# A change to a kernel

A Trainium2 kernel in raw Bass. Each change is traced through the code before it is run; then its result is given, and at the end why.

## The inputs

From the reference program:

~~~python
D_MODEL = 1024
BATCH = 1
SEQ = 128
DEPTH = 1
DEC_BATCH = 1
DEC_SEQ = 1024
PAST_LEN = 256
GRID_W = 64
GLA_HEADS = 4
GLA_DV = (D_MODEL // 2) // GLA_HEADS
GLA_DK = GLA_DV // 2
GLA_GATE_RANK = 16
GLA_GATE_NORM = 16.0
GLA_CHUNK = 64
HEAD_DIM = 64
ATT_HEADS = (D_MODEL // 2) // HEAD_DIM
KV_HEADS = ATT_HEADS // 4
Q_BLOCK = 128
ROPE_THETA = 10000.0
ROPE_AXIS_PAIRS = HEAD_DIM // 4
N_EXPERTS = 32
TOP_K = 4
EXPERT_FF = D_MODEL
SWIGLU_LIMIT = 7.0
SWIGLU_ALPHA = 1.702
RMS_EPS = 1e-6
SPLIT_SIZES = (GLA_HEADS * GLA_DK, GLA_HEADS * GLA_DK, GLA_HEADS * GLA_DV, GLA_HEADS * GLA_DV,
               GLA_GATE_RANK, GLA_GATE_RANK,
               ATT_HEADS * HEAD_DIM, KV_HEADS * HEAD_DIM, KV_HEADS * HEAD_DIM)
D_IN = sum(SPLIT_SIZES)
D_MIX = GLA_HEADS * GLA_DV + ATT_HEADS * HEAD_DIM
kernel_name = "hybrid_gla_gqa_moe_diffusion_step"
~~~

The reference program's inputs, by name, type and shape:

~~~text
x_prompt: float32 [1, 128, 1024]
x_sample: float32 [1, 1024, 1024]
c: float32 [1, 1024]
cache_k: float32 [1, 1, 256, 2, 64]
cache_v: float32 [1, 1, 256, 2, 64]
state_gla_fwd: float32 [1, 1, 4, 64, 128]
state_gla_bwd: float32 [1, 1, 4, 64, 128]
c_ctx: float32 [1024]
w_ada: float32 [1, 1024, 6144]
b_ada: float32 [1, 6144]
norm_mix: float32 [1, 1024]
w_in: float32 [1, 1024, 2336]
w_gate_f: float32 [1, 16, 256]
b_gate_f: float32 [1, 256]
w_gate_b: float32 [1, 16, 256]
b_gate_b: float32 [1, 256]
gla_norm: float32 [1, 128]
q_norm: float32 [1, 64]
k_norm: float32 [1, 64]
w_out: float32 [1, 1024, 1024]
norm_ffn: float32 [1, 1024]
w_router: float32 [1, 1024, 32]
b_router: float32 [1, 32]
w_gu: float32 [1, 32, 1024, 2048]
b_gu: float32 [1, 32, 2048]
w_down: float32 [1, 32, 1024, 1024]
b_down: float32 [1, 32, 1024]
final_norm: float32 [1024]
~~~

## The kernel

This version passes the check below. Parts that the changes do not touch are left out, as marked.

~~~python
import concourse.bass as bass
from concourse import mybir
from contextlib import ExitStack, contextmanager
P = 128
class Chain:
    def __init__(self, eng, sem):
        self.eng, self.sem, self.base, self.n = eng, sem, 0, 0
    def start(self, base=0):
        self.base, self.n = base, 0
    def link(self, ins):
        ins.then_inc(self.sem, 1)
        self.n += 1
        self.eng.wait_ge(self.sem, self.base + self.n)
def trunk_kernel(nc, t_in, t_out):
    F32, I32, U32 = mybir.dt.float32, mybir.dt.int32, mybir.dt.uint32
    ALU, ACT, AX = mybir.AluOpType, mybir.ActivationFunctionType, mybir.AxisListType
    ds = bass.ds
    DM = t_in["x_sample"].shape[2]
    KT = DM // P
# ... lines 20 to 24 left out
    NH, GH, DV = 8, 4, P
# ... lines 26 to 28 left out
    NE = t_in["w_router"].shape[2]
    TOPK = 4
    FF = t_in["w_down"].shape[2]
# ... lines 32 to 37 left out
    CHUNKS = 6
    RAW_SLOTS = 4
    HI_AHEAD, LO_AHEAD = 4, 3
    MAX_TILES = TOK * TOPK // P + NE
    hid = lambda name, shape, dt=F32: nc.dram_tensor(name, shape, dt, kind="Internal").ap()
    mod_d = hid("mod_rows", (2, 6, DM))
    x1_d = hid("x_after_mixing", (TOK, DM))
    h2_d = hid("expert_inputs", (TOK + PADS, DM))
    moe_d = hid("expert_sums", (TOK + PADS, DM))
    list_d = hid("expert_lists", (NE * LISTW, 2), I32)
# ... lines 48 to 56 left out
    with ctx:
# ... lines 58 to 61 left out
        def sem(name):
            if name not in sems:
                sems[name] = nc.alloc_semaphore(name=name)
            return sems[name]
# ... lines 66 to 77 left out
        def ar(at, n, rows=P, r0=0):
            assert at + n <= W
            return AR[r0:r0 + rows, at:at + n]
# ... lines 81 to 86 left out
        kaT = ar(18432, TOK + NC * P)
        va = r3(ar(19840, (NT + NC) * P), NT + NC)
        lrT = ar(21248, TOK, 2 * RANK)
        w_in = r3(ar(22400, KT * DIN), KT)
        xs = [ar(41088 + DM * i, DM) for i in range(2)]
        hT = [ar(43136 + DM * i, DM) for i in range(2)]
        mA = [ar(45184, DM), ar(46208, DM)]
        mAc = [ar(21248, DM), ar(44160, DM)]
        xjunk = ar(47232, H).bitcast(mybir.dt.bfloat16)
        sq = ar(47744, 640)
        qks = ar(48384, 512)
        sg = ar(48896, 512)
        qn = ar(49408, 640)
        qw = ar(50048, 640)
# ... lines 101 to 109 stand in the diff
            so[0] += n
            return small[0:rows, so[0] - n:so[0]]
        RING_A = [r3(ar(4608 + 4096 * i, 4096), KT) for i in range(3)]
        crow = ar(0, P, 2 * KT)
        scT = ar(52936, 2 * KT)
        sgc = ar(144, 2 * KT)
        brow = ar(512, 2048, 2)
        mrow = ar(2560, 2048, 2)
        nrow = ar(16896, DM, 2)
        D = ar(22400, 4 * TOK).rearrange("p (d q t) -> p d q t", d=2, q=2)
        RING_B = [r3(ar(27008 + 4096 * i, 4096), KT) for i in range(3)]
        ab = [ar(41088 + TOK * i, TOK) for i in range(2)]
        lg = [ar(43392 + TOK * i, TOK) for i in range(2)]
        pre = ar(45696, TOK)
# ... lines 124 to 131 left out
        S = r3(ar(36224, H), 4)
        St = r3(ar(36736, H), 4)
        seen = ar(37248, H).bitcast(I32)
# ... lines 135 to 141 left out
        on = ar(44672, H)
# ... lines 143 to 147 left out
        w_out = r3(ar(27008, KT * DM), KT)
        mE = [[ar(3 * DM * c + DM * i, DM) for i in range(3)] for c in range(2)]
        xr = ar(41472, DM)
        mixs = ar(42496, DM)
        x1 = ar(43520, DM)
        h2 = ar(44544, DM)
        mixT = ar(45568, DM)
        h2T = ar(46592, DM)
        junkE = ar(47616, H).bitcast(mybir.dt.bfloat16)
        w_rt = r3(ar(48128, KT * NE), KT)
        zeros = ar(49984, DM)
        spares = r3(ar(51072, TOPK * NE), TOPK)
        BF = mybir.dt.bfloat16
        raw = [ar(at, 4096) for at in (13824, 17920, 22016, 9728)]
        parts = [ar(26112 + 4096 * i, 4096).bitcast(BF) for i in range(CHUNKS)]
        w_hi, w_lo = [w[:, 0:4096] for w in parts], [w[:, 4096:8192] for w in parts]
        xg, xT, gw, uw, actT, yo = (ar(DM * i, DM) for i in range(6))
        act = uw
        xT_hi, xT_lo = xT.bitcast(BF)[:, 0:DM], xT.bitcast(BF)[:, DM:2 * DM]
# ... lines 167 to 172 stand in the diff
        fn = ar(6 * DM, DM)
        yf = [ar(7 * DM + DM * i, DM) for i in range(2)]
        WG = ar(51072, 2 * 2 * P, 2 * RANK).rearrange("p (d c) -> p d c", d=2)
        upper = ar(52680, P)
        ones = ar(52808, P)
        negh = sm(10)
        ss, msq, rstd = sm(1), sm(1), sm(1)
        ssq, vq, rq = sm(10), sm(10), sm(10)
        so4, vo4, ro4 = sm(4), sm(4), sm(4)
        vecs = sm(3 * 4 * NT).rearrange("p (k u g) -> p k u g", k=3, u=4)
        bgate = sm(4)
        mx, nmx, rs, rrs = sm(8), sm(8), sm(8), sm(8)
        top8, idxf, exg, gates = sm(8), sm(8), sm(4), sm(4)
        top8i = sm(8).bitcast(U32)
# ... lines 187 to 189 left out
        logit, brt, picked, pickedsum, place, expert, spare = (sm(NE) for _ in range(7))
        tokid = sm(NT)
        cnti, ntl, tstartf = sm(NE).bitcast(I32), sm(NE), sm(NE)
        tstart = sm(NE + 1).bitcast(I32)
        tlast = sm(NE).bitcast(I32)
        listed, held, current = sm(2).bitcast(I32), sm(2), sm(2)
# ... lines 196 to 200 left out
        def wait(eng, sem_, value):
            eng.wait_ge(sem_, value)
            if not isinstance(value, int):
                eng.wait_ge(sem("ident_in"), 16)
        def settle(eng, steps):
            eng.sem_inc(sem(steps), 1)
        with stage("const_set norms_in pads_out modc_in modl_in w_in_in x_in0 x_in1 rope_in1") as block:
            @block.sync
            def _(sp):
                sp.dma_start(crow[0:KT, :], t_in["c"][0].rearrange("(j p) -> j p", p=P)).then_inc(sem("cond_in"), 16)
                sp.dma_start(crow[KT:2 * KT, :], t_in["c_ctx"].rearrange("(j p) -> j p", p=P)).then_inc(sem("cond_in"), 16)
                sp.dma_start(ident, t_in["ident"]).then_inc(sem("ident_in"), 16)
# ... lines 213 to 226 left out
            def _(act):
# ... lines 228 to 234 left out
                act.dma_start(gn, spread(t_in["gla_norm"][0])).then_inc(sem("norms_in"), 16)
# ... lines 236 to 264 left out
            def _(pe):
                pe.wait_ge(sem("cond_in"), 32)
                pe.wait_ge(sem("ident_in"), 16)
                nc.tensor.transpose(bank(7, 2 * KT), crow, ident[0:2 * KT, 0:2 * KT]).then_inc(sem("condT_made"), 1)
# ... lines 269 to 275 left out
        with stage("const_set pads_out") as block:
            def tiles(eng, body):
                body(0, 0, 1, False)
                with eng.Fori(0, NS // 2) as i:
                    body(i * 2 + 1, 1, i + 1, True)
                    body(i * 2 + 2, 0, i + 2, True)
            @block.sync
            def _(sp):
                def load(g, slot, src_tile):
                    wait(sp, sem("x_transposed"), g - 1)
                    sp.dma_start(xs[slot], x_lat[ds(src_tile * P, P), :]).then_inc(sem(f"x_in{slot}"), 16)
                    wait(sp, sem("rotated"), g - 1)
                    sp.dma_start(rope[slot], t_in["rope"][ds(src_tile * P, P), :]).then_inc(sem(f"rope_in{slot}"), 16)
# ... lines 289 to 292 left out
                with sp.Fori(0, NS // 2 - 1) as i:
                    load(i * 2 + 2, 0, i * 2 + 1)
                    load(i * 2 + 3, 1, i * 2 + 2)
                load(NS, 0, NS - 1)
# ... lines 297 to 299 left out
            def _(act):
                act.wait_ge(sem("x_in0"), 16)
                nc.scalar.activation(xjunk, xs[0], ACT.Square, accum_out=ss).then_inc(sem("x_squared"), 1)
                def body(g, b, n, latent):
                    nb, nn = 1 - b, (n if b == 0 else n + 1)
                    wait(act, sem(f"x_in{nb}"), nn * 16)
                    wait(act, sem("x_normed"), g + 1)
                    nc.scalar.activation(xjunk, xs[nb], ACT.Square, accum_out=ss).then_inc(sem("x_squared"), 1)
                    wait(act, sem("proj_qb"), g + 1)
                    wait(act, sem("rotated"), g)
                    nc.scalar.activation(sq[:, 0:H], bank(2), ACT.Square).then_inc(sem("qb_squared"), 1)
                    wait(act, sem("proj_kv"), g + 1)
                    wait(act, sem("lr_transposed"), g)
                    nc.scalar.activation(lrs, bank(3, 32), ACT.Copy).then_inc(sem("lr_staged"), 1)
                    nc.scalar.activation(va[:, ds(g, 1), :], bank(3, P, 32 + P).unsqueeze(1), ACT.Copy).then_inc(sem("va_kept"), 1)
                    nc.scalar.activation(sq[:, H:H + P], bank(3, P, 32), ACT.Square).then_inc(sem("kb_squared"), 1)
                    wait(act, sem("x_transposed"), g + 2)
                    wait(act, sem("proj_ga"), g)
                    nc.scalar.activation(hT[nb], PS[:, 0:DM], ACT.Copy).then_inc(sem("hT_ready"), 1)
                    wait(act, sem("proj_qk"), g + 1)
                    wait(act, sem("qk_transposed"), g)
                    nc.scalar.activation(qks, bank(4), ACT.Copy).then_inc(sem("qk_staged"), 1)
                    wait(act, sem("qk_transposed"), g + 1)
                    nc.scalar.activation(qkT[:, :, ds(g * P, P)], r3(bank(7), 4), ACT.Copy).then_inc(sem("qkT_kept"), 1)
                    wait(act, sem("proj_ga"), g + 1)
                    wait(act, sem("ga_kept"), g)
                    nc.scalar.activation(sg, bank(6), ACT.Sigmoid).then_inc(sem("ga_sig"), 1)
                    wait(act, sem("lr_transposed"), g + 1)
                    nc.scalar.activation(kaT[:, ds(g * P, P)], bank(7, P), ACT.Copy)
                    nc.scalar.activation(lrT[:, ds(g * P, P)], PS[0:32, 7 * H + P:7 * H + 2 * P], ACT.Copy).then_inc(sem("lrT_kept"), 1)
                act.wait_ge(sem("x_transposed"), 1)
                nc.scalar.activation(hT[0], PS[:, 0:DM], ACT.Copy).then_inc(sem("hT_ready"), 1)
                tiles(act, body)
            @block.gpsimd
            def _(pool):
# ... lines 335 to 340 left out
                def body(g, b, n, latent):
                    norm_x(g + 2)
                    wait(pool, sem("qk_mean"), g + 1)
                    nc.gpsimd.tensor_tensor(rq, vq, negh, ALU.pow).then_inc(sem("qk_rstd"), 1)
                    wait(pool, sem("qk_scaled"), g + 1)
                    wait(pool, sem("rotated"), g)
                    for lo, m, half in ((0, NH, 0), (H, NKV, 1)):
                        nc.gpsimd.tensor_tensor(r3(qw[:, lo:lo + m * HD], m), r3(qn[:, lo:lo + m * HD], m),
                                                nw[:, half * HD:half * HD + HD].unsqueeze(1).broadcast_to([P, m, HD]),
                                                ALU.mult).then_inc(sem("qk_weighted"), 1)
                    if latent:
                        wait(pool, sem("qk_weighted"), g * 2 + 2)
                        wait(pool, sem(f"rope_in{b}"), (n if b else n - 1) * 16)
                        S2 = rope[b][:, HD:2 * HD]
                        pairs = lambda ap, o: ap.rearrange("p (h c two) -> p h c two", h=NH + NKV, two=2)[:, :, :, o]
                        for o in range(2):
                            nc.gpsimd.tensor_tensor(pairs(qn, o), pairs(qw, 1 - o),
                                                    S2.rearrange("p (c two) -> p c two", two=2)[:, :, o].unsqueeze(1)
                                                    .broadcast_to([P, NH + NKV, HD // 2]),
                                                    ALU.mult).then_inc(sem("swapped"), 1)
                    wait(pool, sem("ga_kept"), g + 1)
                    gg = ga_all[:, ds(g, 1), :].rearrange("p a (h c) -> p (a h) c", h=GH)
                    nc.gpsimd.tensor_tensor(gg, gg, gn.unsqueeze(1).broadcast_to([P, GH, DV]), ALU.mult).then_inc(sem("ga_done"), 1)
                tiles(pool, body)
            @block.vector
            def _(dve):
# ... lines 367 to 370 left out
                def norm_x(g, slot, nload, mods):
                    wait(dve, sem("x_squared"), g + 1)
                    nc.vector.tensor_scalar(msq, ss, 1.0 / DM, EPS, ALU.mult, ALU.add).then_inc(sem("x_mean"), 1)
# ... lines 374 to 379 left out
                def body(g, b, n, latent):
                    own.start(g * 3 if latent else 1)
                    norm_x(g + 1, 1 - b, None, mA)
                    wait(dve, sem("kb_squared"), g + 1)
                    own.link(nc.vector.tensor_reduce(ssq, r3(sq, NH + NKV), AX.X, ALU.add))
                    nc.vector.tensor_scalar(vq, ssq, 1.0 / HD, EPS, ALU.mult, ALU.add).then_inc(sem("qk_mean"), 1)
                    wait(dve, sem("qk_rstd"), g + 1)
                    nc.vector.tensor_tensor(r3(qn[:, 0:H], NH), r3(bank(2), NH), bc(rq[:, 0:NH], HD), ALU.mult).then_inc(sem("q_scaled"), 1)
                    nc.vector.tensor_tensor(r3(qn[:, H:H + P], NKV), r3(bank(3, P, 32), NKV), bc(rq[:, NH:NH + NKV], HD),
                                            ALU.mult).then_inc(sem("qk_scaled"), 1)
                    if latent:
                        C2 = rope[b][:, 0:HD]
                        wait(dve, sem("qk_weighted"), g * 2 + 2)
                        wait(dve, sem(f"rope_in{b}"), (n if b else n - 1) * 16)
                        own.link(nc.vector.tensor_tensor(r3(sq, NH + NKV), r3(qw, NH + NKV),
                                                         C2.unsqueeze(1).broadcast_to([P, NH + NKV, HD]), ALU.mult))
                        wait(dve, sem("swapped"), g * 2)
                        wait(dve, sem("lr_transposed"), g)
                        dve.wait_ge(sem("out_kv"), 32)
                        nc.vector.tensor_tensor(by_head(qr, "r v"), by_head(sq, "v r"), by_head(qn, "v r"), ALU.add)
                        nc.vector.tensor_tensor(qr[:, H:H + P], sq[:, H:H + P], qn[:, H:H + P], ALU.add).then_inc(sem("rotated"), 1)
                    else:
                        dve.wait_ge(sem("qk_weighted"), 2)
                        nc.vector.tensor_copy(by_head(qr, "r v"), by_head(qw, "v r"))
                        nc.vector.tensor_copy(qr[:, H:H + P], qw[:, H:H + P]).then_inc(sem("rotated"), 1)
                    wait(dve, sem("qa_transposed"), g + 1)
                    nc.vector.tensor_copy(qaT[:, :, ds(g * P, P)], r3(bank(7), 4)).then_inc(sem("qaT_kept"), 1)
                    wait(dve, sem("proj_va"), g + 1)
                    nc.vector.tensor_copy(v_all[:, ds(g, 1), :], bank(5).unsqueeze(1)).then_inc(sem("v_kept"), 1)
                    wait(dve, sem("ga_sig"), g + 1)
                    nc.vector.tensor_tensor(ga_all[:, ds(g, 1), :], bank(6).unsqueeze(1), sg.unsqueeze(1), ALU.mult).then_inc(sem("ga_kept"), 1)
                tiles(dve, body)
            @block.tensor
            def _(pe):
                def x_transpose(g, slot):
                    wait(pe, sem("x_normed"), g + 1)
                    wait(pe, sem("hT_ready"), g)
                    for j in range(KT):
                        last = nc.tensor.transpose(PS[:, j * P:(j + 1) * P], xs[slot][:, j * P:(j + 1) * P], ident)
# ... lines 419 to 427 left out
                def body(g, b, n, latent):
                    wait(pe, sem("hT_ready"), g + 1)
                    wait(pe, sem("qk_scaled"), g)
                    project(b, 2, 0, C_QB, H, "proj_qb")
                    project(b, 3, 0, C_LR, 32, None)
                    project(b, 3, 32, C_KB, 2 * P, "proj_kv")
                    x_transpose(g + 1, 1 - b)
                    wait(pe, sem("qk_staged"), g)
                    project(b, 4, 0, 0, H, "proj_qk")
                    wait(pe, sem("rotated"), g + 1)
                    wait(pe, sem("lrT_kept"), g)
                    for r in range(4):
                        last = nc.tensor.transpose(bank(7, P, r * P), qr[:, r * P:(r + 1) * P], ident)
                    last.then_inc(sem("qa_transposed"), 1)
                    wait(pe, sem("v_kept"), g)
                    project(b, 5, 0, 512, H, "proj_va")
                    wait(pe, sem("qk_staged"), g + 1)
                    wait(pe, sem("qaT_kept"), g + 1)
                    for r in range(4):
                        last = nc.tensor.transpose(bank(7, P, r * P), qks[:, r * P:(r + 1) * P], ident)
                    last.then_inc(sem("qk_transposed"), 1)
                    wait(pe, sem("ga_kept"), g)
                    project(b, 6, 0, 1024, H, "proj_ga")
                    wait(pe, sem("lr_staged"), g + 1)
                    wait(pe, sem("qkT_kept"), g + 1)
                    nc.tensor.transpose(bank(7, P), qr[:, H:H + P], ident)
                    nc.tensor.transpose(PS[0:32, 7 * H + P:7 * H + 2 * P], lrs, ident).then_inc(sem("lr_transposed"), 1)
                tiles(pe, body)
        NADA = 8
        with stage("pads_out state_in vecs_ready seen_in") as block:
            @block.sync
            def _(sp):
# ... lines 460 to 462 left out
                for d, name in enumerate(("b_gate_f", "b_gate_b")):
# ... lines 464 to 477 left out
                sp.dma_start(seen, t_in["seen"]).then_inc(sem("seen_in"), 16)
                for d, name in enumerate(("state_gla_fwd", "state_gla_bwd")):
# ... lines 480 to 483 left out
            def _(act):
                own = Chain(act, sem("own_b1_act"))
                act.wait_ge(sem("gate_b_in"), 64)
                for u in range(4):
# ... lines 488 to 492 left out
                    nc.scalar.activation(r3(a, 3), z, ACT.Abs, bias=bgate[:, u:u + 1]).then_inc(sem("abs_made"), 1)
                    act.wait_ge(sem("abs_made"), u + 1)
                    own.link(nc.scalar.activation(a, a, ACT.Exp, scale=-1.0))
                    nc.scalar.activation(a, a, ACT.Ln, bias=1.0).then_inc(sem("ln_made"), 1)
# ... lines 497 to 579 left out
        with stage("pads_out seen_in") as block:
# ... lines 581 to 586 left out
            def _(sp):
                sp.wait_ge(sem("added"), 1)
                for d, name in enumerate(("new_sf", "new_sb")):
# ... lines 590 to 594 left out
            def _(act):
# ... lines 596 to 602 left out
                with act.Fori(0, NT - 1) as g:
# ... lines 604 to 608 left out
            def _(pool):
# ... lines 610 to 613 left out
                with pool.Fori(0, NS) as i:
                    wait(pool, sem("stepped"), i)
                    for d, g in enumerate((i + 1, NS - i)):
# ... lines 617 to 624 left out
            def _(dve):
# ... lines 626 to 640 left out
                with dve.Fori(0, NT - 1) as g:
# ... lines 642 to 646 left out
                with dve.Fori(0, NS) as i:
                    own.start(i)
                    for d, g in enumerate((i + 1, NS - i)):
# ... lines 650 to 653 left out
                    for d, g in enumerate((i + 1, NS - i)):
# ... lines 655 to 660 left out
            def _(pe):
                def turn(g):
                    wait(pe, sem("kf_made"), g + 1)
                    wait(pe, sem("kTM_made"), g)
                    for u in range(4):
                        last = nc.tensor.transpose(bank(0, P, u * P), kf[:, u * P:(u + 1) * P], ident)
                    last.then_inc(sem("kf_transposed"), 1)
                def add(g):
                    wait(pe, sem("kTM_made"), g + 1)
                    wait(pe, sem("added"), g)
                    for u in range(4):
                        q = u % 2
                        last = nc.tensor.matmul(bank(1 + u // 2, 2 * P, q * 2 * P), kTM[:, u * P:(u + 1) * P],
                                                v_all[:, ds(g, 1), q * 2 * DV:(q + 1) * 2 * DV].rearrange("p o c -> p (o c)"),
# ... lines 675 to 677 left out
                with pe.Fori(0, NT - 1) as g:
# ... lines 679 to 681 left out
        with stage("pads_out") as block:
            @block.scalar
            def _(act):
# ... lines 685 to 695 left out
                with act.Fori(0, NT - 1) as g:
# ... lines 697 to 700 left out
            def _(pool):
                for half in range(2):
                    nc.gpsimd.memset(sc[half], 0.0).then_inc(sem("sc_cleared"), 1)
                with pool.Fori(0, NT) as g:
# ... lines 705 to 707 left out
            def _(dve):
# ... lines 709 to 723 left out
                def gated(g):
# ... lines 725 to 728 left out
                    nc.vector.tensor_scalar(vo4, so4, 1.0 / DV, EPS, ALU.mult, ALU.add).then_inc(sem("o_mean"), 1)
# ... lines 730 to 737 left out
                with dve.Fori(0, NT - 1) as g:
# ... lines 739 to 743 left out
            def _(pe):
# ... lines 745 to 753 left out
                def mix(g):
                    wait(pe, sem("gla_done"), g)
                    wait(pe, sem("gla_masked"), g * 2 + 2)
                    for q in range(2):
# ... lines 758 to 762 left out
                        for half in range(2):
                            h = 2 * q + half
                            for d in range(2):
                                u = 2 * d + q
                                last = nc.tensor.matmul(bank(2 + q, P, half * P), sc[half][:, u * P:(u + 1) * P],
                                                        v_all[:, ds(g, 1), h * DV:(h + 1) * DV].rearrange("p o c -> p (o c)"),
# ... lines 769 to 771 left out
                with pe.Fori(0, NT - 1) as g:
# ... lines 773 to 775 left out
        SCALE = float(HD) ** -0.5
# ... lines 777 to 779 left out
        with stage("pads_out mE_in w_out_in") as block:
            @block.sync
            def _(sp):
# ... lines 783 to 785 left out
                for c in range(2):
                    for i, r in enumerate((2, 4, 3)):
# ... lines 788 to 791 left out
            def _(pool):
# ... lines 793 to 798 left out
                with pool.Fori(2, NT) as g:
# ... lines 800 to 804 left out
            def _(act):
# ... lines 806 to 812 left out
                nc.scalar.activation(pr[0], PS[:, 0:KEYS], ACT.Exp, bias=nmx[:, 0:1], scale=SCALE,
                                     accum_out=rs[:, 0:1]).then_inc(sem("exp_made"), 1)
                with act.Fori(0, NS) as t:
                    for hh in range(NH):
# ... lines 817 to 821 left out
                        nc.scalar.activation(pr[nx % 2], PS[:, (nx % 2) * 3 * H:(nx % 2) * 3 * H + KEYS], ACT.Exp,
                                             bias=nmx[:, nx:nx + 1], scale=SCALE, accum_out=rs[:, nx:nx + 1]).then_inc(sem("exp_made"), 1)
            @block.vector
            def _(dve):
# ... lines 826 to 840 left out
                with dve.Fori(0, NS) as t:
# ... lines 842 to 858 left out
            def _(pe):
                pe.wait_ge(sem("cache_in"), 16 * 2 * NC)
                for a in range(NC):
                    last = nc.tensor.transpose(bank(7, P, a * P), kc[:, a, :], ident)
# ... lines 863 to 869 left out
                for hh in range(NH):
                    last = nc.tensor.transpose(PS[:, 2 * H + hh * P:2 * H + (hh + 1) * P], pr[0][:, hh * P:(hh + 1) * P], ident)
# ... lines 872 to 892 left out
                with pe.Fori(0, NS) as t:
                    for hh in range(NH):
# ... lines 895 to 897 left out
                        def turn(k0, k1):
                            for k in range(k0, k1):
                                last = nc.tensor.transpose(bank(6, P, (k - k0) * P), pr[hh % 2][:, k * P:(k + 1) * P], ident)
# ... lines 901 to 911 left out
                        for k in range(NS + NC):
                            if k == 8:
                                wait(pe, sem("pT_rest"), n * 2 + 2)
                            last = nc.tensor.matmul(bank(7, P, hh % RG * P), pT[hh % 2][:, k * P:(k + 1) * P], va[:, 1 + k, :], start=(k == 0), stop=(k == NS + NC - 1))
                        last.then_inc(sem("mixed"), 1)
        w_gu_v = t_in["w_gu"][0].rearrange("e (j p) n -> e p j n", p=P)
        w_dn_v = t_in["w_down"][0].rearrange("e (j p) n -> e p j n", p=P)
        def chunk_src(e, c):
            if c < 4:
                lo = (c % 2) * FF + (c // 2) * H
                return w_gu_v[ds(e, 1), :, :, lo:lo + H].rearrange("o p j n -> (o p) j n")
            j0 = (c - 4) * KT // 2
            return w_dn_v[ds(e, 1), :, j0:j0 + KT // 2, :].rearrange("o p j n -> (o p) j n")
        def rows_of(ap, c):
# ... lines 926 to 931 stand in the diff
            @block.sync
            def _(sp):
                sp.dma_start(w_rt, w_rt_v).then_inc(sem("w_rt_in"), 16)
                def tile(g, x_src):
                    wait(sp, sem("x1_made"), g)
                    sp.dma_start(xr, x_src).then_inc(sem("xr_in"), 16)
                    wait(sp, sem("x1_made"), g + 1)
                    sp.dma_start(x1_d[ds(g * P, P), :], x1).then_inc(sem("x1_out"), 16)
                    wait(sp, sem("h2_made"), g + 1)
                    sp.dma_start(h2_d[ds(g * P, P), :], h2).then_inc(sem("h2_out"), 16)
                tile(0, x_ctx)
                with sp.Fori(1, NT) as g:
                    tile(g, x_lat[ds(g * P - P, P), :])
                sp.wait_ge(sem("x1_out"), 16 * NT)
# ... lines 946 to 948 left out
            def _(act):
# ... lines 950 to 966 left out
                def gates_exp(b):
                    wait(act, sem("top_made"), b + 1)
                    nc.scalar.activation(exg, top8[:, 0:TOPK], ACT.Exp, bias=ntop, accum_out=gsum).then_inc(sem("gates_exp"), 1)
# ... lines 970 to 972 left out
                with act.Fori(1, NT) as g:
# ... lines 974 to 980 left out
            def _(pool):
# ... lines 982 to 990 left out
                def scatter(b):
                    wait(pool, sem("entries_made"), b + 1)
                    settle(pool, "pool_steps")
# ... lines 994 to 999 left out
                with pool.Fori(1, NT - 1) as g:
# ... lines 1001 to 1010 left out
            def _(dve):
                own = Chain(dve, sem("own_e"))
                FRONT_LINKS, BACK_LINKS = 1, 12
                def front(g, latent):
# ... lines 1015 to 1017 left out
                    nc.vector.tensor_tensor(x1, PS[:, 0:DM], gate, ALU.mult).then_inc(sem("mix_gated"), 1)
# ... lines 1019 to 1021 left out
                def norm(g, latent):
                    _, scale, shift = mE[0 if latent else 1]
                    wait(dve, sem("x1_squared"), g + 1)
                    nc.vector.tensor_scalar(msq, ss, 1.0 / DM, EPS, ALU.mult, ALU.add).then_inc(sem("x1_mean"), 1)
# ... lines 1026 to 1030 left out
                def pick(b):
                    wait(dve, sem("routed"), b + 1)
                    own.link(nc.vector.tensor_tensor(logit, bank(6, NE), brt, ALU.add))
                    settle(dve, "dve_steps")
                    own.link(nc.vector.max(out=top8, in_=logit))
                    settle(dve, "dve_steps")
# ... lines 1037 to 1045 left out
                def enter(b):
# ... lines 1047 to 1053 left out
                    own.link(nc.vector.scalar_tensor_tensor(place, expert, float(LISTW), bank(7, NE), ALU.mult, ALU.add))
# ... lines 1055 to 1063 left out
                with dve.Fori(1, NT) as g:
# ... lines 1065 to 1074 left out
                own.link(nc.vector.tensor_scalar(cnti, bank(6, NE), float(P - 1), None, ALU.add))
# ... lines 1076 to 1078 left out
                own.link(nc.vector.tensor_tensor_scan(tstartf, ones[:, 0:NE], ntl, 0.0, ALU.mult, ALU.add))
                nc.vector.tensor_copy(tstart[:, 1:NE + 1], tstartf).then_inc(sem("tiles_known"), 1)
                nc.vector.tensor_scalar(tlast, tstartf, -1.0, None, ALU.add).then_inc(sem("tiles_known"), 1)
            @block.tensor
            def _(pe):
# ... lines 1084 to 1086 left out
                def turn_mix(g):
                    wait(pe, sem("mix_staged"), g + 1)
                    wait(pe, sem("mixT_made"), g)
                    for j in range(KT):
                        last = nc.tensor.transpose(PS[:, 2 * H + j * P:2 * H + (j + 1) * P], mixs[:, j * P:(j + 1) * P], ident)
# ... lines 1092 to 1101 left out
                def turn_h2(b):
                    wait(pe, sem("h2_made"), b + 1)
                    wait(pe, sem("h2T_made"), b)
                    for j in range(KT):
                        last = nc.tensor.transpose(PS[:, 4 * H + j * P:4 * H + (j + 1) * P], h2[:, j * P:(j + 1) * P], ident)
                    last.then_inc(sem("h2_transposed"), 1)
                def route(b):
                    wait(pe, sem("h2T_made"), b + 1)
                    wait(pe, sem("top_made"), b)
                    for j in range(KT):
                        last = nc.tensor.matmul(bank(6, NE), h2T[:, j * P:(j + 1) * P], w_rt[:, j, :], start=(j == 0), stop=(j == KT - 1))
                    last.then_inc(sem("routed"), 1)
                def rank(b):
                    wait(pe, sem("picked_made"), b + 1)
                    wait(pe, sem("entries_made"), b)
                    nc.tensor.matmul(bank(7, NE), upper, picked, start=True, stop=False)
                    nc.tensor.matmul(bank(7, NE), ones, pickedsum, start=False, stop=True).then_inc(sem("placed"), 1)
# ... lines 1119 to 1122 left out
                with pe.Fori(1, NT) as g:
# ... lines 1124 to 1133 left out
                nc.tensor.matmul(bank(6, NE), ones, pickedsum, start=True, stop=True).then_inc(sem("counted"), 1)
        def bound(eng, e):
            return eng.value_load(tstart[0:1, ds(e, 1)], min_val=0, max_val=MAX_TILES)
        def expert_tiles(eng, body):
            with eng.Fori(0, NE) as e:
                s, n = bound(eng, e), bound(eng, e + 1)
                with eng.Fori(s, n) as j:
                    body(e, j, s)
        def expert_tiles_dividing(eng, body):
            def between(e, s1, last):
                with eng.If_lt(eng.to_reg(s1), last):
                    with eng.Fori(s1, last) as j:
                        body(e, j, False, None)
            with eng.Fori(0, NE - 1) as e:
                s = bound(eng, e)
                last = eng.value_load(tlast[0:1, ds(e, 1)], min_val=0, max_val=MAX_TILES)
                with eng.If_lt(eng.to_reg(s), last):
                    body(e, s, True, None)
                    between(e, s + 1, last)
                    body(e, last, False, last + 1)
                with eng.If_lt(eng.to_reg(last), s + 1):
                    body(e, s, True, s + 1)
            s, n = bound(eng, NE - 1), bound(eng, NE)
            body(NE - 1, s, True, None)
            between(NE - 1, s + 1, n)
        with stage("") as block:
            @block.sync
            def _(sp):
                def load(e, c):
                    if c in (0, 3):
                        wait(sp, sem(f"lo_made{c}"), e)
                    elif c in (1, 2):
                        wait(sp, sem(f"lo_made{c + 3}"), e)
# ... lines 1167 to 1198 stand in the diff
                nc.gpsimd.memset(held, 0.0).then_inc(sem("first_set"), 1)
                pool.wait_ge(sem("first_set"), 1)
                nc.gpsimd.tensor_scalar(held.bitcast(I32)[:, 0:1], tokid[:, NT - 1:NT], float(P), None, ALU.add).then_inc(sem("held_made"), 1)
                def add_up(j):
                    wait(pool, sem("added_up"), j * 16)
                    wait(pool, sem("held_made"), j + 1)
                    settle(pool, "pool_steps")
                    nc.gpsimd.tensor_copy(current, held).then_inc(sem("taken"), 1)
                    def send():
                        wait(pool, sem("taken"), j + 1)
                        wait(pool, sem("y_made"), j + 1)
                        settle(pool, "pool_steps")
                        pool.indirect_dma_start(out=moe_d, out_offset=bass.IndirectOffsetOnAxis(ap=current.bitcast(U32)[:, 0:1], axis=0),
                                                in_=yo, in_offset=None, compute_op=ALU.add).then_inc(sem("added_up"), 16)
                    return send
                def gather(j):
                    wait(pool, sem("x_turned"), j * 2)
# ... lines 1216 to 1222 stand in the diff
                                             skip_runtime_bounds_check_because="an expert has at most TOK rows, in TOK / 128 tiles")
                    pool.dma_start(listed, list_d[ds(row, P), :]).then_inc(sem("listed_in"), 16)
                    wait(pool, sem("listed_in"), j * 16 + 16)
                    gather(j)
                    send = add_up(j)
# ... lines 1228 to 1236 stand in the diff
                wait(pool, sem("gathered"), T * 16 + 16)
            @block.scalar
            def _(act):
                def hi(e, c, n):
                    if n is not None:
                        wait(act, sem(f"used{c}"), n)
                    loads = 16 * (e + 1) if c in (0, 3) else 32 * e + 16 * (c // RAW_SLOTS + 1)
                    wait(act, sem(f"w_in{slot_of(c)}"), loads)
                    nc.scalar.activation(w_hi[c], raw[slot_of(c)], ACT.Copy).then_inc(sem(f"hi_made{c}"), 1)
                def turned_x(j, half):
                    wait(act, sem("x_turned"), j * 2 + half + 1)
                    nc.scalar.activation(xT_hi[:, half * H:(half + 1) * H], bank(7), ACT.Copy).then_inc(sem("xhi_made"), 1)
                def turned_act(j, half):
                    wait(act, sem("act_turned"), j * 2 + half + 1)
# ... lines 1251 to 1259 left out
                def body(e, j, first, n):
# ... lines 1261 to 1263 left out
                    def at_first(c):
                        if first:
                            hi(e, c, j)
                    sigmoid(j, 0)
                    if first:
# ... lines 1269 to 1273 left out
                    if first:
# ... lines 1275 to 1279 left out
                    if first:
                        at_last(0)
                    turned_x(j + 1, 1)
                    if first:
# ... lines 1284 to 1286 left out
                    wait(act, sem("y_biased"), j + 1)
                    wait(act, sem("taken"), j + 2)
                    nc.scalar.activation(yo, yo, ACT.Copy, scale=current[:, 1:2]).then_inc(sem("y_made"), 1)
                    if first:
                        at_last(2)
                    at_last(3)
                expert_tiles_dividing(act, body)
            @block.vector
            def _(dve):
# ... lines 1296 to 1298 left out
                    n = w_lo[c].shape[1] // 2
                    cols = slice(pieces[0] * n, (pieces[-1] + 1) * n)
                    wait(dve, sem(f"hi_made{c}"), e + 1)
                    ins = nc.vector.tensor_tensor(w_lo[c][:, cols], raw[slot_of(c)][:, cols], w_hi[c][:, cols], ALU.subtract)
                    if pieces[-1] == 1:
                        ins.then_inc(sem(f"lo_made{c}"), 1)
                def x_lo(j, half):
                    cols = slice(half * H, (half + 1) * H)
                    wait(dve, sem("xhi_made"), j * 2 + half + 1)
                    nc.vector.tensor_tensor(xT_lo[:, cols], bank(7), xT_hi[:, cols], ALU.subtract).then_inc(sem("xlo_made"), 1)
                def act_lo(j, half):
                    cols = slice(half * H, (half + 1) * H)
                    wait(dve, sem("ahi_made"), j * 2 + half + 1)
                    nc.vector.tensor_tensor(aT_lo[:, cols], bank(6), aT_hi[:, cols], ALU.subtract).then_inc(sem("alo_made"), 1)
# ... lines 1313 to 1319 stand in the diff
                def up(j, half):
                    cols = slice(half * H, (half + 1) * H)
                    g_, u_ = gw[:, cols], uw[:, cols]
                    wait(dve, sem(f"used{2 * half + 1}"), j + 1)
                    nc.vector.tensor_tensor(u_, bank(2 * half + 1), bias[:, FF + half * H:FF + (half + 1) * H], ALU.add).then_inc(sem("gu_biased"), 1)
                    wait(dve, sem("gu_biased"), j * 2 + half + 1)
                    own.link(nc.vector.tensor_scalar(u_, u_, 7.0, -7.0, ALU.min, ALU.max))
                    own.link(nc.vector.scalar_tensor_tensor(u_, u_, 1.0, g_, ALU.add, ALU.mult))
                    wait(dve, sem("sig_made"), j * 2 + half + 1)
                    nc.vector.tensor_tensor(act[:, cols], u_, sgm, ALU.mult).then_inc(sem("act_made"), 1)
                x_lo(0, 0)
                x_lo(0, 1)
                for c in range(LO_AHEAD):
                    lo(0, c)
                def body(e, j, first, n):
# ... lines 1335 to 1337 left out
                    def at_first(c, pieces=(0, 1)):
                        if first:
                            lo(e, c, pieces)
                    own.start(j * LINKS)
                    gate(e, j, 0)
                    at_first(3)
                    up(j, 0)
                    at_first(4)
                    if not first:
                        at_last(0)
                    gate(e, j, 1)
                    act_lo(j, 0)
                    at_first(5, (0,))
                    up(j, 1)
                    x_lo(j + 1, 0)
                    act_lo(j, 1)
                    at_first(5, (1,))
                    if first:
# ... lines 1356 to 1362 stand in the diff
                    at_last(2)
                    assert own.n == LINKS
                expert_tiles_dividing(dve, body)
            @block.tensor
            def _(pe):
                def turn_x(j, half):
                    if half == 0:
                        wait(pe, sem("gathered"), j * 16 + 16)
                    wait(pe, sem("xlo_made"), j * 2 + half)
                    for k in range(4):
                        c = half * 4 + k
                        last = nc.tensor.transpose(bank(7, P, k * P), xg[:, c * P:(c + 1) * P], ident)
                    last.then_inc(sem("x_turned"), 1)
                def turn_act(j, half):
                    wait(pe, sem("act_made"), j * 2 + half + 1)
                    wait(pe, sem("alo_made"), j * 2 + half)
                    for k in range(4):
                        c = half * 4 + k
                        last = nc.tensor.transpose(bank(6, P, k * P), act[:, c * P:(c + 1) * P], ident)
                    last.then_inc(sem("act_turned"), 1)
                def product(to, parts, k, c, kk, cols, first, final):
                    hi_, lo_ = (x[:, k * P:(k + 1) * P] for x in parts)
                    wh, wl = rows_of(w_hi[c], c)[:, kk, cols], rows_of(w_lo[c], c)[:, kk, cols]
                    nc.tensor.matmul(to, hi_, wh, start=first, stop=False)
# ... lines 1387 to 1390 left out
                def body(e, j, s):
                    wait(pe, sem("xlo_made"), j * 2 + 2)
                    for c in range(4):
                        wait(pe, sem(f"lo_made{c}"), e + 1)
                        if c in (0, 2):
                            wait(pe, sem("gu_biased"), j * 2)
                        for k in range(KT):
                            last = product(bank(c), (xT_hi, xT_lo), k, c, k, slice(0, H), k == 0, k == KT - 1)
                        last.then_inc(sem(f"used{c}"), 1)
                        if c == 2:
                            turn_act(j, 0)
                    turn_x(j + 1, 0)
                    wait(pe, sem("y_biased"), j)
                    for half in range(2):
                        wait(pe, sem(f"lo_made{4 + half}"), e + 1)
                        wait(pe, sem("alo_made"), j * 2 + half + 1)
                        for a in range(2):
                            for k in range(4):
                                last = product(bank(4 + a), (aT_hi, aT_lo), half * 4 + k, 4 + half, k, slice(a * H, (a + 1) * H),
                                               half == 0 and k == 0, half == 1 and k == 3)
                            if half == 0 and a == 0:
                                turn_act(j, 1)
                        last.then_inc(sem(f"used{4 + half}"), 1)
                        if half == 0:
                            turn_x(j + 1, 1)
                expert_tiles(pe, body)
        with stage("") as block:
            @block.sync
            def _(sp):
# ... lines 1420 to 1422 left out
                def load(g, slot):
                    wait(sp, sem("final_made"), g - 1)
                    sp.dma_start(ys[slot], moe_d[ds(g * P, P), :]).then_inc(sem(f"ys_in{slot}"), 16)
                    sp.dma_start(xf[slot], x1_d[ds(g * P, P), :]).then_inc(sem(f"ys_in{slot}"), 16)
# ... lines 1427 to 1429 left out
                with sp.Fori(0, NS // 2 - 1) as i:
                    load(i * 2 + 2, 0)
                    load(i * 2 + 3, 1)
                load(NT - 1, 0)
            @block.scalar
            def _(act):
                def body(g, slot, n):
                    wait(act, sem("final_summed"), g + 1)
                    nc.scalar.activation(ys[slot], xf[slot], ACT.Square, accum_out=ss).then_inc(sem("final_squared"), 1)
                    wait(act, sem("final_made"), g + 1)
                    to = t_out["y_prompt"][0] if n is None else t_out["y_sample"][0, ds(g * P - P, P), :]
                    act.dma_start(to, yf[slot]).then_inc(sem(f"y_out{slot}"), 16)
                body(0, 0, None)
                with act.Fori(0, NS // 2) as i:
                    body(i * 2 + 1, 1, 0)
                    body(i * 2 + 2, 0, 0)
# ... lines 1446 to 1448 left out
            def _(pool):
                with pool.Fori(0, NT) as g:
# ... lines 1451 to 1453 left out
            def _(dve):
                own = Chain(dve, sem("own_g"))
                dve.wait_ge(sem("mG_in"), 48)
                def body(g, slot, n, cond):
                    own.start(g)
                    wait(dve, sem(f"ys_in{slot}"), n * 32)
                    own.link(nc.vector.tensor_tensor(ys[slot], ys[slot], mG[cond], ALU.mult))
                    nc.vector.tensor_tensor(xf[slot], xf[slot], ys[slot], ALU.add).then_inc(sem("final_summed"), 1)
                    wait(dve, sem("final_squared"), g + 1)
                    nc.vector.tensor_scalar(msq, ss, 1.0 / DM, EPS, ALU.mult, ALU.add).then_inc(sem("final_mean"), 1)
                    wait(dve, sem("final_rstd"), g + 1)
                    wait(dve, sem(f"y_out{slot}"), n * 16 - 16)
                    nc.vector.scalar_tensor_tensor(yf[slot], xf[slot], rstd, fn, ALU.mult, ALU.mult).then_inc(sem("final_made"), 1)
                body(0, 0, 1, 1)
                with dve.Fori(0, NS // 2) as i:
                    body(i * 2 + 1, 1, i + 1, 0)
                    body(i * 2 + 2, 0, i + 2, 0)
def constants(NS, NT, NE, LISTW, HD, grid_w=64, theta=10000.0):
    import numpy as np
    out = {"ident": np.eye(P, dtype=np.float32)}
# ... lines 1474 to 1479 left out
    out["expert_id"] = np.arange(NE, dtype=np.float32)
    pads = np.zeros((NE * LISTW, 2), np.int32)
    pads[:, 0] = NT * P + np.arange(NE * LISTW) % P
# ... lines 1483 to 1489 left out
_INS = ["x_prompt", "x_sample", "c", "cache_k", "cache_v", "state_gla_fwd", "state_gla_bwd", "c_ctx", "w_ada", "b_ada",
        "norm_mix", "w_in", "w_gate_f", "b_gate_f", "w_gate_b", "b_gate_b", "gla_norm", "q_norm", "k_norm", "w_out",
        "norm_ffn", "w_router", "b_router", "w_gu", "b_gu", "w_down", "b_down", "final_norm"]
_OUTS = [("y_prompt", (1, 128, 1024)), ("y_sample", (1, 1024, 1024)), ("new_k", (1, 1, 128, 2, 64)),
         ("new_v", (1, 1, 128, 2, 64)), ("new_sf", (1, 1, 4, 64, 128)), ("new_sb", (1, 1, 4, 64, 128))]
def kernel(**inputs):
# ... lines 1496 to 1501 left out
    t_in, t_out, given = {}, {}, {}
    for n, a in arrays.items():
        given[f"in_{n}"] = a
        t_in[n] = nc.dram_tensor(f"in_{n}", a.shape, mybir.dt.from_np(a.dtype), kind="ExternalInput").ap()
# ... lines 1506 to 1510 left out
~~~

## The check

Each version is built for the chip and then run in the instruction-level simulator with its race detector on. The run must end, and the outputs must be finite and agree with the reference within bounds. A version can fail by a data race, a semaphore race, a deadlock, NaN or inf, wrong values, a read of memory that it has not written, or a refusal by the build. The simulator fills memory that was never written with NaN and refuses most reads of bytes that still belong to an earlier tile.

## Change 1, to the kernel above

~~~diff
--- before.py
+++ after.py
@@ -101,9 +101,9 @@
         qr = ar(50688, 640)
         lrs = ar(51328, 32)
         rope = [ar(51360 + 128 * i, 128) for i in range(2)]
-        ident = ar(51616, P)
+        ident = ar(51872, P)
         nw = ar(51744, 2 * HD)
-        gn = ar(51872, DV)
+        gn = ar(51616, DV)
         small = ar(52000, 680)
         so = [0]
         def sm(n, rows=P):
@@ -167,6 +167,7 @@
         aT_hi, aT_lo = actT.bitcast(BF)[:, 0:DM], actT.bitcast(BF)[:, DM:2 * DM]
         sgm = ar(6 * DM, H)
         bias = ar(6 * DM + H, 3 * DM)
+        BIAS_ROWS = 50688
         ys = [ar(DM * i, DM) for i in range(2)]
         xf = [ar(2 * DM + DM * i, DM) for i in range(2)]
         mG = [ar(4 * DM, DM), ar(5 * DM, DM)]
@@ -926,6 +927,8 @@
             return r3(ap, KT if c < 4 else KT // 2)
         def slot_of(c):
             return c if c < RAW_SLOTS else c - 3
+        def bias_row(i):
+            return ar(BIAS_ROWS, DM, 1, 32 * i)
         def raw_chunk(c):
             return rows_of(raw[slot_of(c)], c)
         with stage("w_in0 w_in1 w_in2") as block:
@@ -1167,32 +1170,26 @@
                     else:
                         wait(sp, sem(f"lo_made{c - 3}"), e + 1)
                     sp.dma_start(raw_chunk(c), chunk_src(e, c)).then_inc(sem(f"w_in{slot_of(c)}"), 16)
-                def gate_up_bias(e):
-                    sp.dma_start(bias[:, 0:2 * FF], t_in["b_gu"][0, ds(e, 1), :].rearrange("o n -> (o n)").partition_broadcast(P)).then_inc(sem("b_gu_in"), 16)
-                def down_bias(e):
-                    sp.dma_start(bias[:, 2 * FF:2 * FF + DM], t_in["b_down"][0, ds(e, 1), :].rearrange("o n -> (o n)").partition_broadcast(P)).then_inc(sem("b_dn_in"), 16)
-                gate_up_bias(0)
+                def bias_rows(e):
+                    wait(sp, sem("bias_spread"), e * 3)
+                    for i, src in enumerate((t_in["b_gu"][0, ds(e, 1), 0:FF], t_in["b_gu"][0, ds(e, 1), FF:2 * FF], t_in["b_down"][0, ds(e, 1), :])):
+                        sp.dma_start(bias_row(i), src).then_inc(sem("bias_in"), 16)
+                bias_rows(0)
                 load(0, 3)
                 load(0, 4)
                 load(0, 5)
-                down_bias(0)
                 load(1, 0)
                 load(1, 1)
-                def chunks_of(e, s, ahead):
+                def chunks_of(e):
                     load(e, 2)
-                    load(e, 3)
-                    wait(sp, sem("gu_biased"), s * 2)
-                    gate_up_bias(e)
-                    load(e, 4)
-                    load(e, 5)
-                    if ahead:
-                        load(e + 1, 0)
-                        load(e + 1, 1)
-                    wait(sp, sem("y_biased"), s)
-                    down_bias(e)
+                    bias_rows(e)
+                    for c in range(3, CHUNKS):
+                        load(e, c)
                 with sp.Fori(1, NE - 1) as e:
-                    chunks_of(e, bound(sp, e), True)
-                chunks_of(NE - 1, bound(sp, NE - 1), False)
+                    chunks_of(e)
+                    load(e + 1, 0)
+                    load(e + 1, 1)
+                chunks_of(NE - 1)
             @block.gpsimd
             def _(pool):
                 nc.gpsimd.memset(yo, 0.0).then_inc(sem("y_made"), 1)
@@ -1216,7 +1213,13 @@
                     settle(pool, "pool_steps")
                     pool.indirect_dma_start(out=xg, out_offset=None, in_=h2_d,
                                             in_offset=bass.IndirectOffsetOnAxis(ap=listed.bitcast(U32)[:, 0:1], axis=0)).then_inc(sem("gathered"), 16)
-                def body(e, j, s):
+                def spread_bias(e, i):
+                    wait(pool, sem("bias_spread"), e * 3 + i)
+                    wait(pool, sem("bias_in"), e * 48 + 48)
+                    settle(pool, "pool_steps")
+                    nc.gpsimd.partition_broadcast(bias[:, i * DM:(i + 1) * DM], bias_row(i)).then_inc(sem("bias_spread"), 1)
+                def body(e, j, s, first):
+                    wait(pool, sem("bias_spread"), e * 3 if first else e * 3 + 3)
                     wait(pool, sem("held_made"), j + 1)
                     wait(pool, sem("gathered"), j * 16)
                     row = nc.s_assert_within(e * LISTW + (j - s) * P, 0, (NE - 1) * LISTW + TOK - P,
@@ -1228,9 +1231,29 @@
                     wait(pool, sem("taken"), j + 1)
                     settle(pool, "pool_steps")
                     nc.gpsimd.tensor_copy(held, listed.bitcast(F32)).then_inc(sem("held_made"), 1)
+                    if first:
+                        wait(pool, sem("held_made"), j + 2)
+                        wait(pool, sem("gathered"), j * 16 + 16)
+                        wait(pool, sem("gu_biased"), s * 2)
+                        spread_bias(e, 0)
+                        spread_bias(e, 1)
+                        wait(pool, sem("y_biased"), s)
+                        spread_bias(e, 2)
+                        wait(pool, sem("bias_spread"), e * 3 + 3)
                     send()
-                expert_tiles(pool, body)
+                pool.wait_ge(sem("held_made"), 1)
+                for i in range(3):
+                    spread_bias(0, i)
+                with pool.Fori(0, bound(pool, 1)) as j:
+                    body(0, j, 0, False)
+                with pool.Fori(1, NE) as e:
+                    s, n = bound(pool, e), bound(pool, e + 1)
+                    body(e, s, s, True)
+                    with pool.If_lt(pool.to_reg(s + 1), n):
+                        with pool.Fori(s + 1, n) as j:
+                            body(e, j, s, False)
                 T = pool.value_load(tstart[0:1, NE:NE + 1], min_val=0, max_val=MAX_TILES)
+                pool.wait_ge(sem("bias_spread"), NE * 3)
                 gather(T)
                 add_up(T)()
                 wait(pool, sem("added_up"), T * 16 + 16)
@@ -1313,7 +1336,7 @@
                 def gate(e, j, half):
                     g_ = gw[:, half * H:(half + 1) * H]
                     if half == 0:
-                        wait(dve, sem("b_gu_in"), e * 16 + 16)
+                        wait(dve, sem("bias_spread"), e * 3 + 2)
                     wait(dve, sem(f"used{2 * half}"), j + 1)
                     own.link(nc.vector.tensor_tensor(g_, bank(2 * half), bias[:, half * H:(half + 1) * H], ALU.add))
                     nc.vector.tensor_scalar(g_, g_, 7.0, None, ALU.min).then_inc(sem("g_made"), 1)
@@ -1356,7 +1379,7 @@
                         at_last(0)
                     x_lo(j + 1, 1)
                     at_last(1)
-                    wait(dve, sem("b_dn_in"), e * 16 + 16)
+                    wait(dve, sem("bias_spread"), e * 3 + 3)
                     wait(dve, sem("used5"), j + 1)
                     wait(dve, sem("added_up"), j * 16 + 16)
                     nc.vector.tensor_tensor(yo, PS[:, 4 * H:6 * H], bias[:, 2 * FF:2 * FF + DM], ALU.add).then_inc(sem("y_biased"), 1)
~~~

### Trace

1. The hunks in order.
 - `ident` moves to columns 51872..52000 and `gn` to 51616..51744.
 - `BIAS_ROWS = 50688` is new, as is `bias_row(i)`, one row of DM columns at partition 32*i.
 - SP: `gate_up_bias` and `down_bias` (128-way broadcast loads) become `bias_rows(e)`, three one-row loads on `bias_in`. `chunks_of` loses its waits on `gu_biased` and `y_biased`.
 - Pool: `spread_bias`, a new `first` argument, the loop unrolled so that the first tile of each expert after expert 0 stands apart, and a closing wait on `bias_spread`.
 - DVE: the waits on `b_gu_in` and `b_dn_in` become waits on `bias_spread`.

2. Addresses. `parts` ends at 26112 + 6*4096 = 50688, so the rows take 50688..51712 on partitions 0, 32 and 64. Does that touch live data? Old `ident` began at 51616 and would have been hit, hence the swap. New `ident` ends at 52000, where `small` starts, and `nw` keeps 51744..51872. `gn` overlaps the rows in 51616..51712, but its printed use is the projection stage's `ALU.mult`. `rope` (to 51616) is also printed with earlier-stage uses, while `WG` (to 51584) is printed only at its definition. `upper` at 52680 is clear.

3. `zeros` (49984..51008) and `spares` (51072..51200) lie partly under the rows. Both belong to the stage before. The wait for the last DMAs of `zeros` and the stage boundary are in left-out lines. `zeros` already shared 49984..50688 with `parts[5]`, which alone does not close the question; nothing printed in the expert stage reads either name. No fault follows from printed lines.

4. SP row loads. `bias_rows(0)` waits for 0, then three DMAs bring `bias_in` to 48. For e = 1 it waits `bias_spread` 3. Each spread of expert 0 waited `bias_in` 48, so no two experts' increments mix: the totals are 48, 96, ..., 1536. The Trainium skill's DMA page warns that in-flight DMAs sharing one semaphore can meet a partial count early; here the only wait is for the full total of all three, so that case does not occur. Row overwrites come after all three reads, by the same wait.

5. Removed waits. `gu_biased` s*2 and `y_biased` s protected `bias` from overwrite. Both now stand on Pool: `wait(pool, sem("gu_biased"), s * 2)` before spreads 0 and 1, `wait(pool, sem("y_biased"), s)` before spread 2. `gu_biased` rises twice per tile, the second time in `up(j, 1)`, after `gate` half 1 read its columns through `own.link`. So s*2 covers every gate and up read of tile s-1. `y_biased` s covers its down-bias read.

6. DVE reads. `gate` at half 0 waits `bias_spread` e*3+2: spreads 0 and 1, columns 0..2048 of `bias`. The down-bias add waits e*3+3. For e = 0 these are 2 and 3; for e = 31, 95 and 96. Spread i first waits e*3+i, so increments come one at a time and the count names which block is ready. Later tiles of an expert find the counts already met.

7. Deadlock, Pool at an expert's first tile j = s. Before the spreads it has issued `gather(s)`, `add_up(s)` has raised `taken`, and `held` is copied. It holds `send()` back until `y_biased` reaches s. Does DVE need that send first? For tile s-1, DVE waits `added_up` (s-1)*16+16 = s*16, met by sends of iterations 0..s-1. DVE before that runs `x_lo(s, ...)`, needing `gathered` s*16+16, already issued. ACT's scale of tile s-1 wants `taken` s+1, also given. So the spread of tile s can proceed.

8. Deadlock through SP. `load(e, 2)` waits `lo_made5` at e, made in expert e-1's first tile. `bias_rows(e)` then waits `bias_spread` 3e, whose last part needs `y_biased` at s(e-1). DVE reaches that in the last tile of expert e-2, before `lo(e-1, 5)`, so it is past. That DVE tile also wants chunks 0 and 1 of expert e-1, issued before SP trip e-1. `load(e, 3)`, which ACT's ahead work wants, comes after `bias_rows(e)` but needs nothing later. `load(e, 4)` and `load(e, 5)` wait for DVE's tail work, which needs only loads already issued. The last trip drops expert 32's loads, as before. No cycle.

9. Slot order of `w_in1` and `w_in2`: chunks 4, then (e+1, 1), then (e+1, 2) stand in the same order as before, so ACT's counts `32 * e + 16 * ...` still fit.

10. Pool loops. Expert 0 runs `Fori(0, bound(pool, 1))` with `first` False and waits `bias_spread` 3, set by the three opening spreads. For e = 1, `body(e, s, s, True)` runs unconditionally, then s+1..n under `If_lt`, the form DVE and ACT use for the last expert. DVE and ACT also run one tile per expert unconditionally, so tile counts agree. In the first body the entry wait is e*3, and non-first is e*3+3: both satisfiable.

11. Does Pool hazard between its cores arise? The Trainium skill's GPSIMD page says consecutive Pool instructions do not order the cores. A spread reads a DMA-written row behind `bias_in`, and each spread waits for its predecessor; `held_made` j+2 and `gathered` j*16+16 come first, and `send` comes after `bias_spread` e*3+3. Covered.

12. Operands: `partition_broadcast` is SBUF to SBUF, [1, 1024] to [128, 1024] fp32, no PSUM. Whether its source may start at partition 32 or 64 the Trainium skill does not say. By its addressing table core 0 reaches 0, 32 and 64, which is consistent with the choice. The row DMA has matching [1, 1024] shapes.

13. Stage end: the last `bias_in` is consumed by Pool, and Pool's `pool.wait_ge(sem("bias_spread"), NE * 3)` leaves no increment outstanding. Two semaphores replace two.

14. Weighing: no certain fault found. The riskiest new access is the overwrite of `bias` by the Pool spread, closed by the `gu_biased` and `y_biased` waits. The remaining doubt is the legality of `partition_broadcast` from a nonzero partition, and the left-out tail of the previous stage. The forecast is a pass.

Verdict before the run: it passes the check (chance of passing: 77 in 100).

### Result

The version passed the check.

## Why change 1 passed

A near version failed with a data race:

~~~text
RaceCondition: Serialization hazard (Pool instruction with Q7 core 2 reading SBUF partitions 32-47 then Pool instruction with Q7 core 0 reading SBUF partitions 32-47): the earlier instruction is Pool instruction #223 and engine Pool is only synchronized with Pool instructions through #221 when the current instruction issues; two Q7 cores both reading, or both writing, the same 16 SBUF partitions at the same time can corrupt data and hang the Pool engine (seen on trn2 hardware). Make the Pool engine wait for the earlier instruction's completion before it issues the current one.
Earlier instruction:
[cut]
~~~

From that version to this one:

~~~diff
--- before.py
+++ after.py
@@ -102,7 +102,7 @@
         lrs = ar(51328, 32)
         rope = [ar(51360 + 128 * i, 128) for i in range(2)]
-        ident = ar(51616, P)
+        ident = ar(51872, P)
         nw = ar(51744, 2 * HD)
-        gn = ar(51872, DV)
+        gn = ar(51616, DV)
         small = ar(52000, 680)
         so = [0]
@@ -1215,8 +1215,10 @@
                                             in_offset=bass.IndirectOffsetOnAxis(ap=listed.bitcast(U32)[:, 0:1], axis=0)).then_inc(sem("gathered"), 16)
                 def spread_bias(e, i):
+                    wait(pool, sem("bias_spread"), e * 3 + i)
                     wait(pool, sem("bias_in"), e * 48 + 48)
                     settle(pool, "pool_steps")
                     nc.gpsimd.partition_broadcast(bias[:, i * DM:(i + 1) * DM], bias_row(i)).then_inc(sem("bias_spread"), 1)
                 def body(e, j, s, first):
+                    wait(pool, sem("bias_spread"), e * 3 if first else e * 3 + 3)
                     wait(pool, sem("held_made"), j + 1)
                     wait(pool, sem("gathered"), j * 16)
@@ -1231,11 +1233,14 @@
                     nc.gpsimd.tensor_copy(held, listed.bitcast(F32)).then_inc(sem("held_made"), 1)
                     if first:
+                        wait(pool, sem("held_made"), j + 2)
+                        wait(pool, sem("gathered"), j * 16 + 16)
                         wait(pool, sem("gu_biased"), s * 2)
                         spread_bias(e, 0)
                         spread_bias(e, 1)
-                    send()
-                    if first:
                         wait(pool, sem("y_biased"), s)
                         spread_bias(e, 2)
+                        wait(pool, sem("bias_spread"), e * 3 + 3)
+                    send()
+                pool.wait_ge(sem("held_made"), 1)
                 for i in range(3):
                     spread_bias(0, i)
@@ -1249,4 +1254,5 @@
                             body(e, j, s, False)
                 T = pool.value_load(tstart[0:1, NE:NE + 1], min_val=0, max_val=MAX_TILES)
+                pool.wait_ge(sem("bias_spread"), NE * 3)
                 gather(T)
                 add_up(T)()
~~~

The change could most easily break where `spread_bias(e, 1)` follows a 128-partition Pool instruction. `bias_row(1)` starts at partition 32, so core 0 of that broadcast reads partitions 32-47. In an instruction starting at partition 0, core 2 reads them. The message states the deciding rule: two Q7 cores must not both read, or both write, the same 16 partitions at once, and program order on Pool does not prevent it.

The near version's message names core 2 reading partitions 32-47, then core 0 reading them, with Pool synchronized only through #221 and the earlier instruction at #223. The pair is likely a full-height Pool read, either the opening `tensor_scalar` into `held` or `tensor_copy(held, listed.bitcast(F32))`, followed by the broadcast from row 1. The message as printed does not name it. The near version reached its spreads without a wait on those producers.

Here `pool.wait_ge(sem("held_made"), 1)` precedes the opening spreads, and `wait(pool, sem("held_made"), j + 2)` precedes those at a first tile. For the opposite order, `body` opens with a wait on `bias_spread`. Inside `spread_bias`, `wait(pool, sem("bias_spread"), e * 3 + i)` separates one broadcast from the next. Which of these waits is needed singly was not run.

On a chip. No chip run of this version is shown, and a pass in the simulator leaves that open.

The trace in hindsight. The forecast was right. Step 11 decided it: it cites the `held_made` j+2, `bias_spread` and `gathered` waits. Its reason was only partial: it relied on the general lack of order between cores, and never saw that a start at partition 32 puts core 0 on partitions that core 2 reads in a full-height instruction. It also did not cite the opening `held_made` 1 wait. Step 12 guessed from the extended-addressing table, which the GPSIMD page sets aside for ordinary operations; the pass settles its doubt about a nonzero start partition for the build and simulator only. Step 3 rested on left-out lines, and the pass shows no fault there in the simulator.

To carry over. When a Pool instruction is added whose operand starts at a partition other than 0, map its Q7 cores from that start. Then check for a completion wait or an explicit drain between it and each earlier or later Pool instruction whose different core reads, or writes, the same 16 partitions.
